# A change to a kernel

A Trainium2 kernel in raw Bass. Each change is traced through the code before it is run; then its result is given, and at the end why.

## The inputs

From the reference program:

~~~python
D_MODEL = 1024
BATCH = 1
SEQ = 256
DEPTH = 2
D_FF = 2816
RWKV_HEADS = 8
RWKV_HEAD_DIM = 64
RWKV_WIDTH = RWKV_HEADS * RWKV_HEAD_DIM
RWKV_DECAY_RANK = 32
RWKV_A_RANK = 32
RWKV_GATE_RANK = 96
MLSTM_HEADS = 4
MLSTM_HEAD_DIM = 128
MLSTM_WIDTH = MLSTM_HEADS * MLSTM_HEAD_DIM
MLSTM_CONV = 4
MLSTM_CHUNK = 128
RWKV_COLS = 3 * RWKV_WIDTH + RWKV_DECAY_RANK + RWKV_A_RANK + RWKV_GATE_RANK
MLSTM_COLS = 4 * MLSTM_WIDTH + 2 * MLSTM_HEADS
GATE_COLS = 2 * D_MODEL
N_IN = RWKV_COLS + MLSTM_COLS + GATE_COLS
RMS_EPS = 1e-6
RWKV_GN_EPS = 64e-5
MLSTM_NORM_EPS = 1e-5
L2_EPS = 1e-12
kernel_name = 'hybrid_rwkv7_mlstm_macaron_adaln'
~~~

The reference program's inputs, by name, type and shape:

~~~text
x: float32 [1, 256, 1024]
c: float32 [1, 1024]
ada_w: float32 [2, 1024, 9216]
ada_b: float32 [2, 9216]
norm_g: float32 [2, 3, 1024]
ffn_w_in: float32 [2, 2, 1024, 5632]
ffn_w_out: float32 [2, 2, 2816, 1024]
mix_w_in: float32 [2, 1024, 5800]
rwkv_mu: float32 [2, 1696]
rwkv_w0: float32 [2, 512]
rwkv_w_up: float32 [2, 32, 512]
rwkv_a0: float32 [2, 512]
rwkv_a_up: float32 [2, 32, 512]
rwkv_g_up: float32 [2, 96, 512]
rwkv_k_k: float32 [2, 512]
rwkv_k_a: float32 [2, 512]
rwkv_r_k: float32 [2, 8, 64]
rwkv_ln_g: float32 [2, 512]
rwkv_ln_b: float32 [2, 512]
mlstm_conv_w: float32 [2, 4, 1024]
mlstm_conv_b: float32 [2, 1024]
mlstm_gate_b: float32 [2, 8]
mlstm_ln_g: float32 [2, 512]
branch_w_rwkv: float32 [2, 512, 1024]
branch_w_mlstm: float32 [2, 512, 1024]
mix_w_out: float32 [2, 1024, 1024]
final_g: float32 [1024]
~~~

## The kernel

This version passes the check below. Parts that the changes do not touch are left out, as marked.

~~~python
from contextlib import ExitStack
import numpy as np
import concourse.bass as bass
from concourse import mybir
F32 = mybir.dt.float32
ALU = mybir.AluOpType
ACT = mybir.ActivationFunctionType
AXX = mybir.AxisListType.X
P = 128
D = 1024
KT = D // P
T = 256
# ... lines 13 to 23 left out
NH = 4
# ... lines 25 to 51 left out
USES = NC + N_MIX + NC
FFN_FILL, FFN_CELLS = [2] * PAIRS_FF + [1] * PAIRS_FF, [4] * PAIRS_FF + [2] * PAIRS_FF
FILL = FFN_FILL + [len(b) for b in PROJ] + [2] * KT + [1] * 4 + [1] * 4 + FFN_FILL
CELLS = FFN_CELLS + [3] * (N_PROJ + KT + 4) + [2] * 4 + FFN_CELLS
HELD_FROM, HELD_TO = NC + 4, U_BRANCH + 2
def ring_places():
    last, places, held, had = [-1] * RING_CELLS, [], [], []
# ... lines 59 to 62 left out
    for u in range(DEPTH * USES):
# ... lines 64 to 70 left out
        size = CELLS[u % USES]
# ... lines 72 to 82 left out
    i, at = PAIR_NAMES.index(label), 2 if buffers else 1
# ... lines 84 to 123 left out
    before, done = 0.0, []
# ... lines 125 to 147 left out
    def step(self, label=None, layer=None):
        self.count += 1
        if label is not None:
            key = (self.layer if layer is None else layer, label)
            assert key not in self.labels, key
            self.labels[key] = self.count
        return self.sem, 1
    def close(self):
        self.numbers[self.name] = self.labels
    def at(self, l, label):
        if self.known is None:
            return self.sem, 1
        return self.sem, self.known[(l, label)]
    def last(self, l=None):
        return self.sem, self.count
def trunk(nc, numbers, x_in, c_in, ada_w, ada_b, norm_g, ffn_w_in, ffn_w_out, mix_w_in, rwkv_mu, rwkv_w0,
          rwkv_w_up, rwkv_a0, rwkv_a_up, rwkv_g_up, rwkv_k_k, rwkv_k_a, rwkv_r_k, rwkv_ln_g, rwkv_ln_b,
          conv_w, conv_b, gate_b, mlstm_ln_g, branch_r, branch_m, w_out, final_g, out):
    with ExitStack() as ctx:
        def sb(name, shape):
            return ctx.enter_context(nc.sbuf_tensor(name, shape, F32))
        def sem(name):
            return ctx.enter_context(nc.semaphore(name))
        def view(flat, *shape):
            names = "abcd"[:len(shape)]
            return flat.rearrange("p (" + " ".join(names) + ") -> p " + " ".join(names),
                                  **dict(zip(names, shape)))
# ... lines 175 to 199 left out
        up_g = sb("up_g", [96, RW])
        ident = sb("ident", [P, P])
        ones = sb("ones", [P, T])
# ... lines 203 to 208 stand in the diff
        reset = sb("reset", [P, T])
        eps = sb("eps", [P, 4])
        raw = sb("raw", [P, 12, T + 1])
        raw_wa = sb("raw_wa", [100, T + 1])
        raw_g = sb("raw_g", [96, T + 1])
        low_wa = sb("low_wa", [64, T])
        low_g = sb("low_g", [96, T])
        y_both = sb("y_both", [P, 8, T])
        nle = sb("nle", [P, 8])
# ... lines 218 to 224 stand in the diff
        def carve(*shape):
            size = int(np.prod(shape))
            flat = arena[:, taken[0]:taken[0] + size]
            taken[0] += size
# ... lines 229 to 254 left out
        rows_m = carve(6, T)
        wk = carve(4, P)
        c_aug = carve(NH, 129)
        q_in = carve(4, P)
        prep = taken[0]
        v_aug = carve(TT, NH, 129)
        sig_o = carve(4, T)
        e_t = carve(8, P)
        qk = view(qk_flat, 8, T)
        taken[0] = prep
        sw, cum, aa, kk, kp, d_neg = (carve(2, T) for n in range(6))
# ... lines 266 to 291 left out
        ps = ctx.enter_context(nc.psum_tensor("ps", [P, 8, 512], F32))
        def quad(b):
            return view(ps[:, b, :], 4, P)
        def duo(b):
            return view(ps[:, b, :], 2, T)
# ... lines 297 to 318 left out
        PE = Steps("pe_done", numbers, sem("pe_done"))
        DV = Steps("dve_done", numbers, sem("dve_done"))
        AC = Steps("act_done", numbers, sem("act_done"))
        PO = Steps("pool_done", numbers, sem("pool_done"))
        def slot(l, use, size=SLOT):
# ... lines 324 to 372 left out
        def _(sp):
# ... lines 374 to 380 left out
            def ffn(l, half):
                win = ffn_w_in[l:l + 1, half, :, :].rearrange("a (k p) (g n) -> p (a k) g n", p=P, g=2)
                for p in range(PAIRS_FF):
                    use, col = up_use(half, p), 2 * P * p
                    room(l, use)
                    rows = slice(KT // 2 if l == half == p == 0 else 0, KT)
                    for g in range(2):
                        sp.dma_start(up_weights(l, half, p)[:, rows, g, :], win[:, rows, g, col:col + 2 * P])\
                          .then_inc(full_of(l, use), 16)
                for p in range(PAIRS_FF):
                    use, row = down_use(half, p), 2 * P * p
                    room(l, use)
                    sp.dma_start(view(slot(l, use, 2048), 2, D),
                                 ffn_w_out[l:l + 1, half, row:row + 2 * P, :].rearrange("a (c p) n -> p (a c) n", p=P))\
# ... lines 395 to 405 left out
            for l in range(DEPTH):
# ... lines 407 to 409 left out
                for b, pieces in enumerate(PROJ):
# ... lines 411 to 416 left out
                for ct in range(KT):
                    use = U_GATES + ct
                    room(l, use)
                    for n, col in enumerate((C_GR, C_GM)):
                        sp.dma_start(view(slot(l, use, 2048), 2, 8, P)[:, n],
                                     win[:, :, col + ct * P:col + ct * P + P]).then_inc(full_of(l, use), 16)
                for n in range(4):
                    use = U_BRANCH + n
                    cols = slice(n % 2 * 512, n % 2 * 512 + 512)
# ... lines 426 to 428 left out
                    sp.dma_start(view(slot(l, use, 2048), 4, 512),
                                 (branch_m, branch_r)[n // 2][ll, :, cols].rearrange("a (k p) n -> p (a k) n", p=P))\
# ... lines 431 to 445 left out
        def _(po):
            def fill(tile, value, label=None):
                if PO.last(None)[1]:
                    po.wait_ge(*PO.last(None))
                po.memset(tile, value).then_inc(*PO.step(label))
            def keep(tile, op, base, pattern, cm, other, label=None):
                po.wait_ge(*PO.last(None))
                po.affine_select(out=tile, in_=tile, compare_op=op, fill=other, base=base,
                                 pattern=pattern, channel_multiplier=cm).then_inc(*PO.step(label))
            for u in range(2):
                po.dma_start(ada_stage[:, u], first_rows(0, u)).then_inc(ada_full[u], 16)
            fill(ident[:, :], 0.0)
            keep(ident[:, :], ALU.not_equal, 0, [[-1, P]], 1, 1.0, "ident")
            fill(ones[:, :], 1.0, "ones")
            for n, value in enumerate((RMS_EPS, GN_EPS, ML_EPS, float(np.log(2.0 ** 8)))):
                fill(eps[:, n:n + 1], value, "eps" if n == 3 else None)
            fill(spread[:, :], 0.0)
            for q in range(4):
                keep(spread[:, :], ALU.not_equal, -32 * q, [[-1, 32]], 1, 1.0, "spread" if q == 3 else None)
            fill(rows_b[:, :], 0.0, "rows_b")
            fill(cols_m[:, :], 0.0)
            fill(raw[:, :, 0:1], 0.0)
            fill(raw_wa[:, 0:1], 0.0)
# ... lines 469 to 471 left out
            fill(headsum[:, :], 1.0)
            keep(headsum[:, 64:128], ALU.is_ge, -64, [[0, 64]], 1, 0.0)
            keep(headsum[:, 0:64], ALU.is_ge, 63, [[0, 64]], -1, 0.0)
# ... lines 475 to 480 stand in the diff
                v = view(tile, P // size, size)
                keep(v, ALU.is_ge, 0, [[-size, P // size], [0, size]], 1, 0.0)
                keep(v, ALU.is_ge, size - 1, [[size, P // size], [0, size]], -1, 0.0)
            def of_chunks(tile):
                for c in range(2):
                    po.wait_ge(*PO.last(None))
                    rows = slice(64 * c, 64 * c + 64)
                    po.tensor_copy(tile[rows, :], full[rows, rows]).then_inc(*PO.step())
            full = y_r[:, 0, 0:P]
            for n, (size, first) in enumerate(((16, 1), (64, 0), (64, 1), (64, 0))):
                fill(full, 1.0)
                keep(full, ALU.is_ge, -first, [[1, P]], -1, 0.0)
                diagonal_blocks(full, size)
                of_chunks(mask_t[:, n, :])
            for n, size in enumerate((16, 32, 64)):
                fill(full, 1.0)
                keep(full, ALU.is_ge, -1, [[-1, P]], 1, 0.0)
                diagonal_blocks(full, size)
                of_chunks(mask_n[:, n, :])
            for n in (2, 1):
                po.wait_ge(*PO.last(None))
                po.tensor_tensor(mask_n[:, n, :], mask_n[:, n, :], mask_n[:, n - 1, :], ALU.subtract)\
                  .then_inc(*PO.step("constants" if n == 1 else None))
            for l in range(DEPTH):
                for half in range(2):
                    for n, (layer, col) in enumerate(ada_blocks(l, half)):
                        for h in range(UNITS):
                            v = ADA_BEFORE[l, half] * UNITS + n * UNITS + h
                            po.wait_ge(ada_done, 4 * (v + 1) if v < 2 else 16 + 2 * (v - 1))
                            if v == 0:
                                po.wait_ge(*landed(0, up_use(0, 1)))
                            if half and n == 0:
                                po.wait_ge(*DV.at(l, "merge 3"))
                            po.dma_start(wide_stage(v), unit_rows(layer, col, h)).then_inc(ada_full[v % 2], 16)
            PO.close()
        @block.scalar
        def _(ac):
            def act(out_, in_, func, label=None, **kw):
                nc.scalar.activation(out_, in_, func, **kw).then_inc(*AC.step(label))
            def scaled_ahead(l, name):
                for k in range(KT):
                    if k % 2 == 0:
                        ac.wait_ge(*DV.at(l, f"x {name} {k // 2}"))
                    act(scaled[:, k, 0:T], x[:, k, :], ACT.Identity, f"scaled {name} {k}", scale=scale_c[:, k:k + 1])
# ... lines 525 to 527 left out
            def root(l, name):
                ac.wait_ge(*PE.at(l, f"sum {name}"))
                act(rs[:, :], ps[:, 6, 0:T], ACT.Ln, scale=1.0 / D, bias=eps[:, 0:1])
                ac.wait_ge(*AC.last())
                act(rs[:, :], rs[:, :], ACT.Exp, f"rs {name}", scale=-0.5)
            def modulated(l, name, tiles=(0, 1, 2, 4, 6)):
                for k in tiles:
                    ac.wait_ge(*DV.at(l, f"normed {name} {max(k, k // 2 * 2 + (k > 1))}"))
                    act(hT[:, k, :], hT[:, k, :], ACT.Identity, f"hT {name} {k}",
                        scale=scale_c[:, k:k + 1], bias=shift_c[:, k:k + 1])
# ... lines 538 to 541 left out
            def ffn(l, half, before):
                nc.scalar.preload_act_table(ACT.Silu)
                for s in range(STEPS):
# ... lines 545 to 568 left out
                    nc.scalar.activation(part[:, 0, :], ps[:, bank_x, 0:256], ACT.Copy).then_inc(x_copied, 1)
# ... lines 570 to 572 left out
                    nc.scalar.activation(part[:, 1, :], ps[:, bank_x, 0:256], ACT.Copy).then_inc(x_copied, 1)
                    ac.wait_ge(z_products, 2 * i + 1)
                    nc.scalar.activation(part[:, 2, :], ps[:, bank_z, 0:256], ACT.Copy).then_inc(z_copied, 1)
                    ac.wait_ge(x_products, 3 * i + 3)
                    nc.scalar.activation(part[:, 3, :], ps[:, bank_x, 0:256], ACT.Copy).then_inc(x_copied, 1)
                gates_of(l, half, PAIRS_FF - 1)
                ac.wait_ge(*PE.at(l, f"P1 {half}"))
                act(quarters[:, 0, :, 0, :], quad(0), ACT.Copy, f"P1 {half}")
# ... lines 581 to 583 left out
            def params_of(l, first=0, end=N_PARAM_DMAS):
                def rows(src):
                    return src.rearrange("a (r p) -> (a r) p", p=P)
                ll = slice(l, l + 1)
                params = (
                    (rows_a[R_ADA:R_ADA + 72, :], rows(ada_b[ll, :])),
                    (rows_a[R_NORM:R_NORM + 24, :], norm_g[ll, :, :].rearrange("a n (r p) -> (a n r) p", p=P)),
                    (rows_b[RB_MU:RB_MU + 12, :], rows(rwkv_mu[ll, 0:C_WA])),
                    (rows_b[RB_MUWA:RB_MUWA + 1, 0:64], rwkv_mu[ll, C_WA:C_G]),
                    (rows_b[RB_MUG:RB_MUG + 1, 0:96], rwkv_mu[ll, C_G:C_Q]),
                    (rows_b[RB_W0:RB_W0 + 4, :], rows(rwkv_w0[ll, :])),
                    (rows_b[RB_A0:RB_A0 + 4, :], rows(rwkv_a0[ll, :])),
                    (rows_b[RB_KK:RB_KK + 4, :], rows(rwkv_k_k[ll, :])),
                    (rows_b[RB_KA:RB_KA + 4, :], rows(rwkv_k_a[ll, :])),
                    (rows_b[RB_RK:RB_RK + 4, :], rwkv_r_k[ll, :, :].rearrange("a (r h) n -> (a r) (h n)", h=2)),
                    (rows_b[RB_LNG:RB_LNG + 4, :], rows(rwkv_ln_g[ll, :])),
                    (rows_b[RB_LNB:RB_LNB + 4, :], rows(rwkv_ln_b[ll, :])),
                    (rows_b[RB_CW:RB_CW + 32, :], conv_w[ll, :, :].rearrange("a w (r p) -> (a w r) p", p=P)),
                    (rows_b[RB_CB:RB_CB + 8, :], rows(conv_b[ll, :])),
                    (rows_b[RB_MLG:RB_MLG + 4, :], rows(mlstm_ln_g[ll, :])),
# ... lines 604 to 612 left out
            for t in range(TT):
                for n in range(2):
                    ac.wait_ge(*PE.at(None, f"x turned {t} {n}"))
                    act(x[:, 4 * n:4 * n + 4, t * P:t * P + P], quad(2 * t + n), ACT.Copy, f"x {t} {n}")
# ... lines 617 to 621 left out
            for n in range(2):
                ac.wait_ge(*PE.at(None, f"row {n}"))
                act(xn[0:1, n, 0:BLOCK], ps[0:1, n, :], ACT.Copy, f"row {n}")
                ac.wait_ge(*DV.at(None, f"factors {n}"))
                modulated(None, "start", ((0, 1, 2), (4, 6))[n])
            ac.wait_ge(*PO.at(None, "rows_b"))
            for l in range(DEPTH):
                AC.layer = l
                ffn(l, 0, (l - 1, "half 1") if l else (None, "start"))
                ac.wait_ge(*PO.at(None, "constants"))
# ... lines 632 to 634 left out
                def raw_tiles(first, bank, label):
                    ac.wait_ge(*PE.at(l, label))
                    act(raw[:, first:first + 2, 1:T + 1], duo(bank), ACT.Copy, label)
                def conv_tiles(first, bank, label):
                    ac.wait_ge(*PE.at(l, label))
                    act(conv_in[:, first:first + 2, 3:T + 3], duo(bank), ACT.Copy, label)
                def first_of(label):
# ... lines 642 to 645 left out
                    act(parts_of(label)[1], ps[:, bank, 0:P], ACT.Copy, f"{label} first")
                def gates(place):
                    for s in gate_steps(place):
                        if s % 16 == 15:
                            ct = s // 16
                            ac.wait_ge(*PE.at(l, f"gates {ct}"))
                            act(branch_gates[:, ct], duo(GATE_BANK[ct]), ACT.Sigmoid, f"gates {ct}")
                def sigmoids(g):
                    ac.wait_ge(*PE.at(l, f"up w {g}"))
                    ac.wait_ge(*PE.at(l, f"up {g}"))
                    for n, (dst, rows) in enumerate(((sw, RB_W0), (aa, RB_A0))):
                        for q in range(2):
                            p = 2 * g + q
                            act(dst[:, q, :], duo(6 + n)[:, q, :], ACT.Sigmoid, f"sigmoids {g}" if n and q else None,
                                bias=par_b[:, rows + p:rows + p + 1])
                    for q in range(2):
# ... lines 662 to 664 left out
                        act(kk[:, q, :], raw[:, 4 + p, 1:T + 1], ACT.Square, f"kk squared {g}" if q else None,
                            scale=par_b[:, RB_KK + p:RB_KK + p + 1])
                def decays(g):
                    ac.wait_ge(*DV.at(l, f"cum {g}"))
                    act(d_neg[:, :, :], cum[:, :, :], ACT.Exp, scale=DECAY)
                    act(sw[:, :, :], sw[:, :, :], ACT.Exp, scale=-DECAY)
                    act(pend[:, g, :], nle[:, :], ACT.Exp)
                    ac.wait_ge(*AC.last())
                    act(cum[:, :, :], cum[:, :, :], ACT.Exp, f"decays {g}", scale=-DECAY)
                    ac.wait_ge(*DV.at(l, f"kk floor {g}"))
                    act(kk[:, :, :], kk[:, :, :], ACT.Ln, scale=2.0 ** 16)
                    ac.wait_ge(*AC.last())
                    act(kk[:, :, :], kk[:, :, :], ACT.Exp, f"kk norm {g}", scale=-0.5, bias=eps[:, 3:4])
                ac.wait_ge(*PE.at(l, "low rank"))
                act(raw_wa[:, 1:T + 1], ps[0:100, 1, 0:256], ACT.Identity, "low rank w",
                    bias=par_b[0:100, RB_BI:RB_BI + 1])
                act(raw_g[:, 1:T + 1], ps[0:96, 1, 256:512], ACT.Copy, "low rank")
                ac.wait_ge(*PE.at(l, "k 0"))
# ... lines 683 to 692 stand in the diff
                act(R[:, fa, :], R[:, fa, :], ACT.Exp, scale=-1.0)
                ac.wait_ge(*AC.last(l))
                act(R[:, fa, :], R[:, fa, :], ACT.Ln, "ln f", bias=1.0)
                first_of("k 1")
                ac.wait_ge(*DV.at(l, "m rows"))
                act(R[:, en, :], R[:, en, :], ACT.Exp, scale=-1.0)
                act(R[:, wi, 0:P], R[:, c_, 0:P], ACT.Exp, bias=tiny[:, 1:2])
                act(R[:, wi, P:T], R[:, m_, P:T], ACT.Exp, "m exps", scale=-1.0, bias=tiny[:, 2:3])
# ... lines 701 to 716 left out
                act(e_t[:, :, :], e_t[:, :, :], ACT.Exp, "e")
                ac.wait_ge(*DV.at(l, "convolved"))
                act(qk[:, :, :], qk[:, :, :], ACT.Silu, "qk ready")
                ac.wait_ge(*PE.at(l, "o 0"))
                act(sig_o[:, 0:2, :], duo(0), ACT.Sigmoid, "o 0")
# ... lines 722 to 728 stand in the diff
                ac.wait_ge(*PE.at(l, "o 1"))
                act(sig_o[:, 2:4, :], duo(1), ACT.Sigmoid, "o 1")
                first_of("gates 0")
                ac.wait_ge(*DV.at(l, "m variance"))
                act(stat[:, 1, 0:8], stat[:, 1, 0:8], ACT.Sqrt, "m deviation", scale=1.0 / P, bias=eps[:, 2:3])
# ... lines 734 to 739 left out
                for g in range(2):
# ... lines 741 to 743 left out
                    for name, dst, bank in (("v", v_tm, 0), ("a", az, 2), ("b", b_tm, 1), ("k", k_tm, 3)):
                        ac.wait_ge(*PE.at(l, f"turned {name} {g}"))
                        if name == "a":
                            act(az[:, :, 0:64], view(ps[:, bank, :], 8, 64), ACT.Copy, f"turned a {g}")
                        else:
                            act(dst[:, :, :, :], view(ps[:, bank, :], 2, 2, P), ACT.Copy, f"turned {name} {g}")
                    gates(f"masks {g} b")
                    def copy(label, dst, bank):
                        for n in range(2):
                            four = slice(4 * n, 4 * n + 4)
                            ac.wait_ge(*PE.at(l, f"{label} {g} {n}"))
                            act(dst[:, four, :], view(ps[:, 3 * n + bank, 0:256], 4, 64), ACT.Copy, f"{label} {g} {n}")
# ... lines 756 to 761 left out
                    act(az[:, :, 64:128], view(ps[:, 1, :], 8, 64), ACT.Copy, f"z0 {g}")
                    gates(f"inverse {g} b")
                    copy("g32", p2, 1)
                    if g:
                        ac.wait_ge(*DV.at(l, "r 0 variance"))
                        act(stat[:, 1, 0:8], stat[:, 1, 0:8], ACT.Sqrt, "r 0 deviation", scale=1.0 / 64,
# ... lines 768 to 771 left out
                    for n in range(2):
                        ac.wait_ge(*PE.at(l, f"uz {g} {n}"))
                        act(uz[:, 4 * n:4 * n + 4, :], quad(3 * n), ACT.Copy, f"uz {g} {n}")
                    ac.wait_ge(*PE.at(l, f"h {g}"))
                    h_c = h_s.rearrange("p (q c) n -> p c q n", q=2)
                    act(h_c[:, 0::2], view(ps[:, 4, 0:256], 2, 2, 64), ACT.Copy)
                    act(h_c[:, 1], view(ps[:, 5, 0:128], 2, 64), ACT.Copy, f"h {g}")
# ... lines 779 to 782 left out
                act(stat[:, 1, 0:8], stat[:, 1, 0:8], ACT.Sqrt, "r 1 deviation", scale=1.0 / 64, bias=eps[:, 1:2])
                gates("tail")
                for p in range(3):
# ... lines 786 to 788 left out
                    act(out_parts[:, 7, :], ps[:, 2 * p, 0:P], ACT.Copy, f"out first {p}")
# ... lines 790 to 805 left out
            act(rstd[:, :], ps[:, 0, 0:TT], ACT.Sqrt, "root", scale=1.0 / D, bias=eps[:, 0:1])
            ac.wait_ge(*DV.at("end", "rstd"))
            for t in range(TT):
                ac.wait_ge(*PE.at("end", f"x turned {t} 1"))
                act(xn[:, t, 512:1024], ps[:, END_BANKS[2 * t + 1], :], ACT.Identity, f"out {t} 1", scale=rstd[:, t:t + 1])
            AC.close()
        @block.vector
        def _(dv):
            V = nc.vector
            def link(l, ins, label=None):
                ins.then_inc(*DV.step(label))
                dv.wait_ge(*DV.last(l))
            def free(ins, label=None):
                ins.then_inc(*DV.step(label))
# ... lines 820 to 995 left out
            def token_sums(l, name):
                dv.wait_ge(*PO.at(None, "constants"))
# ... lines 998 to 1135 left out
            for l in range(DEPTH):
# ... lines 1137 to 1142 left out
                dv.wait_ge(*PO.at(None, "constants"))
# ... lines 1144 to 1167 left out
                def pair(label, dst):
# ... lines 1169 to 1177 left out
                    link(l, V.tensor_tensor(sums[:, 1:3, :], sums[:, 0:1, :].broadcast_to([P, 2, P]),
# ... lines 1179 to 1203 left out
                        shift(raw[:, i, 1:T + 1], raw[:, i, 0:T], par_b[:, RB_MU + i:RB_MU + i + 1],
                              raw[:, i, 1:T + 1], f"shifted {i}", shift_tmp[:, i % 2, :])
                def gate_rows():
                    dv.wait_ge(*AC.at(l, "ln f"))
# ... lines 1208 to 1221 stand in the diff
                def prep_first(g):
                    pair = slice(2 * g, 2 * g + 2)
                    bonus = sets[g][3][:, 0]
# ... lines 1225 to 1238 left out
                    for q in range(2):
                        p = 2 * g + q
                        free(V.scalar_tensor_tensor(bonus[:, q, :], raw[:, p, 1:T + 1], par_b[:, RB_RK + p:RB_RK + p + 1],
                                                    kp[:, q, :], ALU.mult, ALU.mult),
                             f"bonus weights {g}" if q else None)
                    dv.wait_ge(*PE.at(l, f"kk norm {g}"))
                    free(V.tensor_scalar(kk[:, :, :], duo(4), L2_EPS * L2_EPS, None, ALU.max), f"kk floor {g}")
                def prep_last(g):
                    ar, bt, kt, hats = sets[g]
                    pair = slice(2 * g, 2 * g + 2)
                    r_, k_, v_ = (raw[:, 4 * n + 2 * g:4 * n + 2 * g + 2, 1:T + 1] for n in range(3))
                    dv.wait_ge(*PE.at(l, f"bonus {g}"))
                    free(V.tensor_tensor(y_r[:, pair, :], duo(5), v_, ALU.mult), f"bonus {g}")
                    dv.wait_ge(*AC.at(l, f"kk norm {g}"))
                    for q in range(2):
                        p = 2 * g + q
                        free(V.scalar_tensor_tensor(kk[:, q, :], k_[:, q, :], par_b[:, RB_KK + p:RB_KK + p + 1],
                                                    kk[:, q, :], ALU.mult, ALU.mult))
                    dv.wait_ge(*DV.last(l))
                    link(l, V.tensor_tensor(aa[:, :, :], kk[:, :, :], aa[:, :, :], ALU.mult))
# ... lines 1259 to 1262 left out
                    chunk_end = pend[:, g, :].unsqueeze(2).broadcast_to([P, 8, 64])
                    free(V.tensor_tensor(bt[:, :, :], aa[:, :, :], d_neg[:, :, :], ALU.mult))
                    link(l, V.tensor_tensor(kt[:, :, :], kp[:, :, :], d_neg[:, :, :], ALU.mult))
                    free(V.scalar_tensor_tensor(ar[:, :, :, 0, :], by_tile(kk), -1.0, by_tile(sw), ALU.mult, ALU.mult))
# ... lines 1267 to 1269 left out
                def convolved(first, label=None):
                    if label is not None:
                        dv.wait_ge(*AC.at(l, label))
                    for i in (first, first + 1):
# ... lines 1274 to 1276 left out
                                                par_b[:, RB_CB + i:RB_CB + i + 1], ALU.mult, ALU.add))
                        for w in range(3):
                            link(l, V.scalar_tensor_tensor(qk[:, i, :], conv_in[:, i, w:w + T], tap(w), qk[:, i, :],
                                                           ALU.mult, ALU.add),
# ... lines 1281 to 1287 stand in the diff
                dv.wait_ge(*AC.at(l, "low rank"))
                shift(raw_wa[0:64, 1:T + 1], raw_wa[0:64, 0:T], par_b[0:64, RB_MUWA:RB_MUWA + 1], low_wa[:, :], None,
                      shift_tmp[0:64, 0, :])
                shift(raw_g[:, 1:T + 1], raw_g[:, 0:T], par_b[0:96, RB_MUG:RB_MUG + 1], low_g[:, :],
# ... lines 1292 to 1306 left out
                pair_sums("mk 1")
                conv_pair("mk 0", 4)
                prep_last(1)
                conv_pair("mk 1", 6)
# ... lines 1311 to 1322 stand in the diff
                for t in range(TT):
                    dv.wait_ge(*PE.at(l, f"mv {t}"))
                    free(V.tensor_copy(v_aug[:, t, :, 0:128], quad(2 + t)), f"mv {t}")
                dv.wait_ge(*AC.at(l, "e"))
                scale = float(P) ** -0.5
                for c in range(2):
                    dv.wait_ge(*PE.at(l, f"scores {c}"))
                    free(V.scalar_tensor_tensor(e_t[:, 4 * c:4 * c + 4, :], quad(4 + c), scale,
                                                e_t[:, 4 * c:4 * c + 4, :], ALU.mult, ALU.mult), f"weights {c}")
                dv.wait_ge(*PE.at(l, "inter spread"))
                free(V.scalar_tensor_tensor(q_in[:, :, :], quad(7), scale, qk[:, 0:4, P:T], ALU.mult, ALU.mult),
                     "q_in")
                pair_sums("gates 0")
                pair_sums("gates 1")
                dv.wait_ge(*PE.at(l, "num"))
                num = ps[:, 4:8, :].rearrange("p a (b c) -> p (a b) c", b=2)
# ... lines 1339 to 1345 stand in the diff
                    free(V.tensor_tensor(ym4[:, c], num[:, 4 * c:4 * c + 4, 0:128],
                                         stat[:, 2, 4 * c:4 * c + 4].unsqueeze(2).broadcast_to([P, 4, P]),
                                         ALU.mult), "num read" if c else None)
                dv.wait_ge(*DV.last(l))
# ... lines 1350 to 1353 left out
                for h in range(NH):
# ... lines 1355 to 1357 left out
                    free(V.scalar_tensor_tensor(y_m[:, h, :], duo(4 + h // 2)[:, h % 2, :],
# ... lines 1359 to 1361 left out
                for g in range(2):
# ... lines 1363 to 1367 left out
                    for q in range(2):
                        dv.wait_ge(*PE.at(l, f"m_t {g} {q}"))
                        for h in range(2):
                            free(V.tensor_tensor(m_t[:, 4 * q + h:4 * q + h + 3:2], view(ps[:, 2 * h + q, :], 2, 4, 64),
                                                 mask_t[:, :, :].unsqueeze(1).broadcast_to([P, 2, 4, 64]), ALU.mult),
                                 f"m_t {g} {2 * h + q}")
                    dv.wait_ge(*PE.at(l, f"m_n {g}"))
                    for m in range(3):
                        free(V.tensor_tensor(m_n[:, m].rearrange("p (e h) n -> p h e n", h=2),
                                             ps[:, 4:6, 0:256].rearrange("p h (e n) -> p h e n", n=64),
                                             mask_n[:, m, :].unsqueeze(1).unsqueeze(1).broadcast_to([P, 2, 4, 64]),
                                             ALU.mult), f"m_n {g} {m}")
                        if m == 0:
                            dv.wait_ge(*DV.at(l, f"m_t {g} 3"))
                            free(V.tensor_tensor(xt[:, :, :], m_t[:, :, 0, :],
                                                 ident2[:, :].unsqueeze(1).broadcast_to([P, 8, 64]), ALU.add),
# ... lines 1384 to 1404 left out
                    for size, label in ((32, "xt 8"), (64, "xt 32")):
                        for n in range(2):
                            grow(label, n)
                            dv.wait_ge(*DV.last(l))
                            flipped(f"x{size}", n, p2t, xt)
# ... lines 1410 to 1415 left out
                    free(V.tensor_tensor(view(diag.rearrange("p a b -> p (a b)"), 2, 2, 64),
                                         ident2[:, :].unsqueeze(1).unsqueeze(1).broadcast_to([P, 2, 2, 64]),
                                         view(pend[:, g, :], 2, 4)[:, :, 1:3].unsqueeze(3).broadcast_to([P, 2, 2, 64]),
# ... lines 1419 to 1440 left out
                for p in range(4):
                    scratch = y_tmp[:, p % 2, :]
                    dv.wait_ge(*PE.at(l, f"y turned {p // 2}"))
                    link(l, V.tensor_scalar(scratch, duo(2 * (p // 2))[:, p % 2, :], par_b[:, RB_LNG + p:RB_LNG + p + 1],
# ... lines 1445 to 1523 left out
        def _(pe):
            def mm(out_, lhsT, rhs, start=True, stop=True, **kw):
                return nc.tensor.matmul(out_, lhsT, rhs, start=start, stop=stop, **kw)
            def turn(out_, in_):
                n = in_.shape[0]
                return nc.tensor.transpose(out_, in_, ident[0:n, 0:n])
# ... lines 1530 to 1565 left out
            def ffn(l, half, name, before):
# ... lines 1567 to 1620 left out
                def last_sums():
# ... lines 1622 to 1630 left out
                    if half and l + 1 == DEPTH:
                        pe.wait_ge(g_full, 16)
                        turn(ps[:, 7, 128:136], rows_c[:, :]).then_inc(*PE.step("final column"))
# ... lines 1634 to 1680 left out
            pe.wait_ge(*PO.at(None, "ident"))
            turn(ps[:, 4, 0:8], rows_c[:, :]).then_inc(*PE.step("c columns"))
            pe.wait_ge(x_full, 16)
            pe.wait_ge(*PO.at(None, "spread"))
# ... lines 1685 to 1698 left out
            def row_columns(n, at):
                pe.wait_ge(*AC.at(None, f"row {n}"))
# ... lines 1701 to 1714 left out
            ada_row(0, 0, KT).then_inc(*PE.step("row 0"))
# ... lines 1716 to 1722 left out
            ada_row(1, 0, ROW_TILES).then_inc(*PE.step("row 1"))
# ... lines 1724 to 1730 left out
            for l in range(DEPTH):
                PE.layer = l
                ffn(l, 0, "half 0", (l - 1, "half 1") if l else (None, "start"))
                pe.wait_ge(*PO.at(None, "constants"))
# ... lines 1735 to 1739 left out
                def product(out_, w, cols, tokens=None, after=False):
                    for k in range(KT):
                        if after:
                            hT_ready(l, "half 0", k)
                        if tokens is None:
                            last = mm(out_, w[:, k, cols], hT[:, k, :], start=(k == 0), stop=(k == KT - 1))
                        else:
                            last = mm(out_, hT[:, k, tokens], w[:, k, cols], start=(k == 0), stop=(k == KT - 1))
# ... lines 1748 to 1751 left out
                def tile(bank, n, w, at, rows=P, label=None, after=False):
                    last = product(ps[0:rows, bank, n * 256:n * 256 + 256], w, slice(at, at + rows), after=after)
# ... lines 1754 to 1787 left out
                def gates(place):
                    for s in gate_steps(place):
# ... lines 1790 to 1796 left out
                        last = mm(duo(GATE_BANK[ct])[:, half, :], w[:, k, :], hT[:, k, :], start=(k == 0),
# ... lines 1798 to 1804 left out
                def r_up(g):
                    for q in range(2):
                        p = 2 * g + q
                        for n, rows in enumerate((slice(0, 32), slice(32, 64))):
                            last = mm(duo(6 + n)[:, q, :], up_wa[rows, p * P:p * P + P], low_wa[rows, :])
# ... lines 1810 to 1812 left out
                def kk_norm(g):
                    pe.wait_ge(*AC.at(l, f"kk squared {g}"))
                    mm(ps[:, 4, :], headsum[:, :], kk.rearrange("p q n -> p (q n)")).then_inc(*PE.step(f"kk norm {g}"))
                def bonus(g):
                    pe.wait_ge(*DV.at(l, f"bonus weights {g}"))
# ... lines 1818 to 1826 stand in the diff
                      lambda k: w[:, k, 2 * P:3 * P]).then_inc(*PE.step("proj 0"))
                owed[0] = True
                w = block_of(1)
                tile(1, 0, w, 0, rows=100, after=True)
                tile(1, 1, w, 128, rows=96, label="low rank")
                tile(0, 1, w, 224, label="k 0")
# ... lines 1833 to 1840 stand in the diff
                tile(0, 0, w, 256)
                owed[0] = True
                pe.wait_ge(*AC.at(l, "tanh"))
                pe.wait_ge(*DV.at(l, "low rank shifted"))
# ... lines 1845 to 1855 left out
                bonus(0)
# ... lines 1857 to 1869 left out
                pe.wait_ge(*DV.at(l, "kk floor 0"))
# ... lines 1871 to 1874 left out
                pe.wait_ge(*DV.at(l, "bonus 0"))
                bonus(1)
# ... lines 1877 to 1881 left out
                def values(half, at, *tiles):
                    for t in tiles:
                        last = product(ps[:, 2 + t, half * 256:half * 256 + 256], w, slice(at, at + 256),
                                       slice(t * P, t * P + P))
                        if half:
                            last.then_inc(*PE.step(f"mv {t}"))
                values(0, 128, 0, 1)
# ... lines 1889 to 1902 stand in the diff
                tile(0, 0, w, 256)
                owed[0] = True
                w = block_of(9)
                tile(0, 1, w, 0, label="o 0")
                pe.wait_ge(*AC.at(l, "qk ready"))
                pe.wait_ge(*DV.at(l, "e args"))
                pe.wait_ge(*DV.at(l, "kk floor 1"))
                for c in range(2):
                    for h in range(NH):
                        last = mm(quad(4 + c)[:, h, :], qk[:, 4 + h, c * P:c * P + P], qk[:, h, c * P:c * P + P])
                    last.then_inc(*PE.step(f"scores {c}"))
                for h in range(NH):
# ... lines 1915 to 1921 stand in the diff
                pe.wait_ge(*DV.at(l, "mv 0"))
                for h in range(NH):
                    if h % 2 == 0:
                        pe.wait_ge(*DV.at(l, f"weights {h // 2}"))
                    last = mm(duo(4 + h // 2)[:, h % 2, 0:129], wk[:, h, :], v_aug[:, 0, h, :])
# ... lines 1927 to 1933 left out
                for i in range(8):
                    c, h = divmod(i, NH)
                    dst = ps[:, 4 + i // 2, (i % 2) * 256:(i % 2) * 256 + 129]
                    last = mm(dst, e_t[:, i, :], v_aug[:, c, h, :], stop=(c == 0))
# ... lines 1938 to 1946 left out
                chunks = [slice(64 * c, 64 * c + 64) for c in range(2)]
                def turned_heads():
                    pe.wait_ge(*DV.at(l, "m normed"))
                    for h in range(NH):
                        for c in range(2):
                            last = turn(duo(4 + h // 2)[:, h % 2, c * P:c * P + P], yn_m[:, c, h * P:h * P + P])
                        if h % 2:
                            last.then_inc(*PE.step(f"y_m {h // 2}"))
                for g in range(2):
                    ar, bt, kt, hats = sets[g]
                    heads = [(q, t, h, slice(64 * h, 64 * h + 64)) for q in range(2) for t in range(TT)
                             for h in range(2)]
                    def tokens(t, c=None):
                        return slice(t * P, t * P + P) if c is None else slice(t * P + 64 * c, t * P + 64 * c + 64)
                    def turned(name, bank, source):
                        pe.wait_ge(*DV.at(l, f"m_t {g} {bank}"))
                        for n in range(4):
                            last = turn(ps[:, bank, n * P:n * P + P], source(n // 2, n % 2))
# ... lines 1965 to 1972 left out
                    for q in range(2):
                        for t in range(TT):
                            for n, src in enumerate((bt, kt)):
                                for h in range(2):
                                    for c in range(2):
                                        hh = slice(64 * h, 64 * h + 64)
# ... lines 1979 to 2223 left out
~~~

## The check

Each version is built for the chip and then run in the instruction-level simulator with its race detector on. The run must end, and the outputs must be finite and agree with the reference within bounds. A version can fail by a data race, a semaphore race, a deadlock, NaN or inf, wrong values, a read of memory that it has not written, or a refusal by the build. The simulator fills memory that was never written with NaN and refuses most reads of bytes that still belong to an earlier tile.

## Change 1, to the kernel above

~~~diff
--- before.py
+++ after.py
@@ -203,6 +203,7 @@
         headsum = sb("headsum", [P, P])
         spread = sb("spread", [P, 32])
         ident2 = sb("ident2", [P, 64])
+        quarters_of = sb("quarters_of", [P, P])
         mask_t = sb("mask_t", [P, 4, 64])
         mask_n = sb("mask_n", [P, 3, 64])
         neg_mask = sb("neg_mask", [P, P])
@@ -218,7 +219,7 @@
         pend = sb("pend", [P, 2, 8])
         stat = sb("stat", [P, 4, 16])
         cols_m = sb("cols_m", [P, 20])
-        tiny = sb("tiny", [4, 4])
+        tiny = sb("tiny", [P, 4])
         arena = sb("arena", [P, 16128])
         taken = [0]
         t_sums = view(y_both[:, :, :].rearrange("p a b -> p (a b)"), 4, 4, P)
@@ -475,6 +476,9 @@
             fill(ident2[:, :], 0.0)
             keep(ident2[:, :], ALU.not_equal, 0, [[-1, 64]], 1, 1.0)
             keep(ident2[:, :], ALU.not_equal, -64, [[-1, 64]], 1, 1.0)
+            po.wait_ge(*PO.last(None))
+            po.tensor_tensor(view(quarters_of[:, :], NH, 32), ident[:, 64:68].unsqueeze(2).broadcast_to([P, NH, 32]),
+                             ident[:, 96:100].unsqueeze(2).broadcast_to([P, NH, 32]), ALU.add).then_inc(*PO.step())
             fill(neg_mask[:, :], 0.0)
             keep(neg_mask[:, :], ALU.is_ge, 0, [[1, P]], -1, NEG)
             def diagonal_blocks(tile, size):
@@ -683,10 +687,10 @@
                 act(raw[:, 5, 1:T + 1], duo(0)[:, 1, :], ACT.Copy, "k 0")
                 c_, nm, wi, lf, en, m_ = range(6)
                 li, fp, fa = c_, nm, wi
-                R = rows_m[0:4]
+                R = rows_m
                 ac.wait_ge(*PE.at(l, "i f"))
-                act(R[:, li, :], ps[0:4, 5, 0:256], ACT.Copy)
-                act(R[:, fp, :], ps[0:4, 4, 0:256], ACT.Copy, "i f")
+                act(R[:, li, :], ps[:, 5, 0:256], ACT.Copy)
+                act(R[:, fp, :], ps[:, 4, 0:256], ACT.Copy, "i f")
                 ac.wait_ge(*AC.last(l))
                 act(R[:, fa, :], R[:, fp, :], ACT.Abs)
                 ac.wait_ge(*AC.last(l))
@@ -722,7 +726,7 @@
                 ac.wait_ge(*PE.at(l, "k turned"))
                 for h in range(NH):
                     act(wk[:, h, :], quad(6)[:, h, :], ACT.Copy, "wk" if h == 3 else None,
-                        scale=cols_m[:, 16 + h:17 + h])
+                        scale=cols_m[:, h:h + 1])
                 for b in range(2):
                     ac.wait_ge(*PE.at(l, f"state {b}"))
                     act(c_aug[:, 2 * b:2 * b + 2, :], duo(4 + b)[:, :, 0:129], ACT.Copy, f"state {b}")
@@ -1208,14 +1212,14 @@
                     link(l, V.scalar_tensor_tensor(R[:, lf, :], R[:, fp, :], 0.0, R[:, fa, :], ALU.min, ALU.subtract))
                     for c in range(2):
                         w = slice(c * P, c * P + P)
-                        link(l, V.tensor_tensor_scan(R[:, en, w], ones[0:4, w], R[:, lf, w], 0.0, ALU.mult, ALU.add))
+                        link(l, V.tensor_tensor_scan(R[:, en, w], ones[:, w], R[:, lf, w], 0.0, ALU.mult, ALU.add))
                     link(l, V.tensor_tensor(R[:, c_, :], R[:, li, :], R[:, en, :], ALU.subtract))
-                    link(l, V.tensor_tensor_scan(R[:, m_, 0:P], ones[0:4, 0:P], R[:, c_, 0:P], -3e38,
+                    link(l, V.tensor_tensor_scan(R[:, m_, 0:P], ones[:, 0:P], R[:, c_, 0:P], -3e38,
                                                  ALU.mult, ALU.max))
                     free(V.tensor_scalar(tiny[:, 1:2], R[:, m_, P - 1:P], -1.0, None, ALU.mult))
                     link(l, V.tensor_tensor(tiny[:, 0:1], R[:, m_, P - 1:P], R[:, en, P - 1:P], ALU.add))
                     free(V.tensor_copy(tiny[:, 2:3], tiny[:, 0:1]))
-                    link(l, V.tensor_tensor_scan(R[:, m_, P:T], ones[0:4, 0:P], R[:, c_, P:T], tiny[:, 0:1],
+                    link(l, V.tensor_tensor_scan(R[:, m_, P:T], ones[:, 0:P], R[:, c_, P:T], tiny[:, 0:1],
                                                  ALU.mult, ALU.max))
                     free(V.tensor_scalar(R[:, nm, :], R[:, m_, :], -1.0, None, ALU.mult))
                     link(l, V.tensor_tensor(R[:, en, :], R[:, en, :], R[:, m_, :], ALU.add), "m rows")
@@ -1281,7 +1285,7 @@
                                  "convolved" if i == 7 and w == 2 else None)
                 c_, nm, wi, lf, en, m_ = range(6)
                 li, fp, fa = c_, nm, wi
-                R = rows_m[0:4]
+                R = rows_m
                 shifted(0)
                 in_token_sums()
                 pair_sums("k 1")
@@ -1311,12 +1315,12 @@
                 convolved(2)
                 convolved(4)
                 dv.wait_ge(*PE.at(l, "m columns"))
-                link(l, V.tensor_copy(cols_m[:, :], ps[:, 5, 0:20]), "cols_m")
+                link(l, V.tensor_copy(cols_m[:, :], view(ps[:, 4:6, :].rearrange("p a b -> p (a b)"), 32, 32)[:, 12:32, 0]), "cols_m")
                 for c in range(2):
                     for h in range(NH):
                         free(V.scalar_tensor_tensor(
                             e_t[:, 4 * c + h, :], duo(6 + h // 2)[:, h % 2, c * P:c * P + P],
-                            cols_m[:, 4 * c + h:4 * c + h + 1], neg_mask[:, :], ALU.add, ALU.min),
+                            cols_m[:, 4 + 4 * c + h:5 + 4 * c + h], neg_mask[:, :], ALU.add, ALU.min),
                             "e args" if c == 1 and h == 3 else None)
                 convolved(6)
                 free(V.memset(v_aug[:, :, :, 128:129], 1.0))
@@ -1339,7 +1343,7 @@
                 den, size = stat[:, 3, 0:8], stat[:, 2, 0:8]
                 link(l, V.tensor_copy(den, num[:, :, 128:129].rearrange("p a b -> p (a b)")))
                 link(l, V.scalar_tensor_tensor(size, den, -1.0, den, ALU.mult, ALU.max))
-                link(l, V.tensor_tensor(size, size, cols_m[:, 8:16], ALU.max))
+                link(l, V.tensor_tensor(size, size, cols_m[:, 12:20], ALU.max))
                 link(l, V.reciprocal(stat[:, 2, 0:8], stat[:, 2, 0:8]))
                 ym4 = yn_m.rearrange("p a (b c) -> p a b c", b=4)
                 for c in range(2):
@@ -1818,9 +1822,10 @@
                     mm(ps[:, 5, :], headsum[:, :], sets[g][3][:, 0].rearrange("p q n -> p (q n)"))\
                         .then_inc(*PE.step(f"bonus {g}"))
                 c_, nm, wi, lf, en, m_ = range(6)
-                R = rows_m[0:4]
-                def head_rows(h):
-                    return ident[0:4, h:h + 1].broadcast_to([4, P])
+                R = rows_m
+                def head_rows(out_, h, row, cols):
+                    rows = slice(32 * h, 32 * h + 32)
+                    return mm(out_, spread[rows, 0:1].broadcast_to([32, P]), R[rows, row, cols])
                 sets = layer_sets[l]
                 w = block_of(0)
                 ahead(l, "half 0", lambda k: w[:, k, 0:P], lambda k: w[:, k, P:2 * P],
@@ -1833,8 +1838,9 @@
                 owed[0] = True
                 pe.wait_ge(*AC.at(l, "low rank w"))
                 pe.wait_ge(*DV.at(l, "proj 0"))
-                mm(ps[0:4, 5, 0:256], ident[64:68, 64:68], raw_wa[64:68, 1:T + 1])
-                mm(ps[0:4, 4, 0:256], ident[96:100, 96:100], raw_wa[96:100, 1:T + 1]).then_inc(*PE.step("i f"))
+                for bank, rows in ((5, slice(64, 68)), (4, slice(96, 100))):
+                    last = mm(ps[:, bank, 0:256], quarters_of[rows, :], raw_wa[rows, 1:T + 1])
+                last.then_inc(*PE.step("i f"))
                 pair("k 1")
                 w = block_of(2)
                 pe.wait_ge(*AC.at(l, "k 0"))
@@ -1889,14 +1895,15 @@
                 owed[0] = True
                 pe.wait_ge(*AC.at(l, "sigmoids 1"))
                 pe.wait_ge(*DV.at(l, "m rows"))
-                for h in range(NH):
-                    last = mm(duo(6 + h // 2)[:, h % 2, :], head_rows(h), R[:, nm, :])
+                for h in (0, 2, 1, 3):
+                    head_rows(duo(6 + h // 2)[:, h % 2, :], h, nm, slice(0, T))
                 w = block_of(8)
                 values(1, 0, 0)
                 pe.wait_ge(*AC.at(l, "m exps"))
                 pe.wait_ge(*DV.at(l, "bonus 1"))
-                for n, (row, c) in enumerate(((c_, 0), (c_, 1), (en, 0), (en, 1), (wi, 0))):
-                    last = mm(ps[:, 5, 4 * n:4 * n + 4], R[:, row, c * P:c * P + P], ident[0:4, 0:4])
+                pe.wait_ge(*DV.at(l, "kk floor 1"))
+                for n, (row, c) in enumerate(((wi, 0), (c_, 0), (c_, 1), (en, 0), (en, 1))):
+                    last = turn(quad(4 + (n + 3) // 4)[:, (n + 3) % 4, :], R[:, row, c * P:c * P + P])
                 last.then_inc(*PE.step("m columns"))
                 values(1, 0, 1)
                 pe.wait_ge(*DV.at(l, "mk 1"))
@@ -1915,7 +1922,7 @@
                     last = turn(quad(6)[:, h, :], qk[:, 4 + h, 0:P])
                 last.then_inc(*PE.step("k turned"))
                 for h in range(NH):
-                    last = mm(quad(7)[:, h, :], head_rows(h), R[:, wi, P:T])
+                    last = head_rows(quad(7)[:, h, :], h, wi, slice(P, T))
                 last.then_inc(*PE.step("inter spread"))
                 tile(1, 0, w, 128)
                 pe.wait_ge(*AC.at(l, "wk"))
~~~

### Trace

1. The hunks, in order.
- a. New SBUF tensor `quarters_of` [128, 128].
- b. `tiny` grows from [4, 4] to [128, 4].
- c. Pool: a `tensor_tensor` writes `quarters_of` from `ident[:, 64:68]` and `ident[:, 96:100]`, one more unlabelled `PO.step()`.
- d. ACT: `R = rows_m` (128 partitions); the copies read `ps[:, 5, 0:256]` and `ps[:, 4, 0:256]`.
- e. ACT: the `wk` scale moves to `cols_m[:, h:h + 1]`.
- f. DVE `gate_rows`: `ones[0:4]` becomes `ones[:]`.
- g. DVE: `R = rows_m`.
- h. DVE: `cols_m` is read through a view over banks 4 and 5; the `e_t` column index gains 4.
- i. DVE: `cols_m[:, 12:20]` for the denominator floor.
- j. PE: `head_rows` issues a matmul on partitions `32h:32h+32`.
- k. PE: "i f" matmuls write 128 partitions of banks 5 and 4.
- l. PE: the `nm` broadcast runs in order 0, 2, 1, 3 into banks 6 and 7; five transposes into banks 4 and 5; new wait on "kk floor 1".
- m. PE: "inter spread" uses the new `head_rows` into `quad(7)`.

2. Hunks a, b, c. Growth is 512 bytes per partition; `tiny` already reserved its 16 bytes on all partitions. `quarters_of[p, 32h + j] = ident[p, 64+h] + ident[p, 96+h]`, which is 1 for p = 64+h or p = 96+h. Is `ident` complete, and is the new write ordered? `po.wait_ge(*PO.last(None))` precedes it, and the following `fill(neg_mask...)` waits on `PO.last` again. PE reads it after `pe.wait_ge(*PO.at(None, "constants"))`, a later step in the chain. `PO.at` looks counts up by label, so the extra step shifts the later label "constants" and the waits on it together.

3. Hunk k. For bank 5, `out[32h+j, t] = sum over r of quarters_of[64+r, 32h+j] * raw_wa[64+r, t] = raw_wa[64+h, t]`. Bank 4 gives `raw_wa[96+h, t]`. Head h now sits on partitions 32h to 32h+31. Both operands start on partition 64 or 96, and the output on 0. The two matmuls are different row tiles but go to banks 5 and 4, so they share no bank. Do partitions 4 to 127 still have a reader? The waits are "low rank w" and DVE "proj 0"; what "proj 0" reads is left out. Columns 0:256 of those banks on partitions 0:4 were guarded by these waits before, and the printed readers of banks 4 and 5 read all partitions at once.

4. Hunks d, f, g. All 128 partitions of `ps[:, 5, 0:256]` and `ps[:, 4, 0:256]` are written by step 3 before "i f". Rows of `R`: li and fp by the copies, fa by `Abs`, lf, en, c_, m_, nm by `gate_rows`, wi by the two `Exp`. Each is written on 128 partitions before its read. `tiny` columns 0, 1, 2 are written in `gate_rows` before "m rows". `ones` is [128, 256], and both inputs of each scan start in quadrant 0. `rows_m` is carved before `prep`, so the prep tiles do not alias it; the carves of lines 229 to 254 are left out.

5. Hunk j. `keep(spread, not_equal, -32*q, [[-1, 32]], 1, 1.0)` puts 1 where p − 32q − j = 0. Column 0 is therefore 1 on partitions 0, 32, 64, 96. `spread[32h:32h+32, 0:1]` broadcast to [32, 128] selects the first row, so `out[m, t] = R[32h, row, t]`, the value of head h. The arithmetic matches the old selection. The contraction is now 32 rows starting at partition 32h, and the Trainium skill, "TensorE: Matmul & The Clock Gate", states that the row tile follows the operands' start partition and that matmuls in distinct row groups run concurrently, starting about 4 ns apart.

6. Hunk l, transposes and indices. n = 0: `quad(4)[:, 3]` gets wi chunk 0. n = 1 to 4: `quad(5)[:, 0..3]` get c_ 0, c_ 1, en 0, en 1. The view splits 1024 columns into 32 blocks of 32; block 12 starts at column 384 of bank 4. Blocks 12 to 15 are wi heads 0 to 3, 16 to 23 are c_, 24 to 31 are en. So `cols_m[0:4]` = wi, `[4:12]` = c_, `[12:20]` = en, which agrees with hunks e, h and i (c = 1, h = 3 gives column 11). Every byte read was written by the transposes. Bank 4's reader `tensor_scalar(kk, duo(4), ...)` is covered by the new wait on "kk floor 1"; bank 5's by "bonus 1". The later scores into banks 4 and 5 wait on "e args", which follows the linked `cols_m` copy. That closes the reuse on both sides.

7. Hunk l, the `nm` broadcast. Is "e args" still covered now that `last` is dropped? It never carried an increment; "m columns" comes later on PE, and matmuls complete in program order. The banks:
- h = 0: row tile 0, bank 6, columns 0:256.
- h = 2: row tile 64, bank 7, columns 0:256.
- h = 1: row tile 32, bank 6, columns 256:512.
- h = 3: row tile 96, bank 7, columns 256:512.

Neighbours alternate banks, but h = 0 and h = 1 share bank 6 on all four quadrants with one matmul between them and no wait. Each streams 256 columns, far longer than the few nanoseconds between starts, so they can overlap. The same holds for h = 2 and h = 3 in bank 7.

8. Hunk m. Trips: h = 0 writes `quad(7)[:, 0]` from row tile 0, h = 1 `quad(7)[:, 1]` from row tile 32, h = 2 from 64, h = 3 from 96. All four outputs lie in bank 7, on 128 partitions, 128 fp32 columns each. Between them stands no `pe.wait_ge` and no increment; only the last carries `then_inc(*PE.step("inter spread"))`. Before the change all four used `ident[0:4, ...]` and `R = rows_m[0:4]`, one row tile. The Trainium skill, "PSUM — Partial Sum Buffer", states that different row tiles may not access the same bank at the same time, that software must synchronise them, and that two such writes into one bank and quadrant raise the collision error from 4 fp32 columns up. Disjoint columns do not help, since the guard is by bank and quadrant. Program order fixes the order of start and end, not the absence of overlap. This is an unguarded bank conflict between adjacent instructions.

9. Neighbours of hunk m. The "k turned" transposes before it write bank 6, and `tile(1, 0, w, 128)` after it writes bank 1. `R[:, wi, P:T]` is covered by the earlier wait on "m exps". No further conflict there.

10. Weighing. Indices, values and first writes close in steps 2 to 6, and no wait was removed. The operands start on partitions 0, 32, 64, 96 as the tile rule asks, so a refusal at build does not follow from the printed lines. Two places remain, both of one kind: the `nm` broadcast of step 7, reached first, where same-bank row tiles are separated by a single matmul, and "inter spread" of step 8, where four row tiles write bank 7 back to back on every schedule. The forecast is a PSUM bank conflict between TensorE row tiles in layer 0, at step 7 if the gap of one matmul does not count as separation, otherwise at step 8.

Verdict before the run: it fails with a data race (chance of passing: 27 in 100).

### Result

The version failed with a data race.

~~~text
PsumBankConflict: PSUM bank conflict (core 0): PE WRITE(ps) and the earlier PE WRITE(ps) both use PSUM bank 6, partitions 0-31, and nothing orders them: the earlier instruction is PE instruction #1222 and engine PE is only synchronized with PE instructions through #1176. PSUM collision: two Tensor Engine matmuls from different row tiles (stationary operands at SBUF partitions 0 and 32, tiling mode 32x128) write the same PSUM bank quadrant (partitions 0-127 and 0-127) without ordering. The PE array runs different row tiles of one tiling mode concurrently; on trn2 this is NRT error 1004 (PSUM_COLLISION) at 4 or more fp32 columns per matmul and silently wrong sums at 1-2 columns.
Prior Instruction I-6862 :  PE Matmult wait:S[dve_done]>=160 out=[dt.float32@ps_set+3072:[[4096, 128], [1, 256]]] in=[dt.float32@arena_set+10008:[[16128, 32], [1, 256]], dt.float32@spread_set:[[32, 32], [0, 128]]] start_tensor_calc=True stop_tensor_calc=True tile_size=(32, 128) tile_position=(0, 0) 
Current Instruction I-6864 :  PE Matmult out=[dt.float32@ps_set+3328:[[4096, 128], [1, 256]]] in=[dt.float32@arena_set+526104:[[16128, 32], [1, 256]], dt.float32@spread_set+1024:[[32, 32], [0, 128]]] start_tensor_calc=True stop_tensor_calc=True tile_size=(32, 128) tile_position=(32, 0) 
~~~

## Trying a fix

Step 7 found this fault. PE instruction #1222 is I-6862, a `head_rows` matmul at `tile_position=(0, 0)`; I-6864 is at `(32, 0)`. They are h = 0 and h = 1 in bank 6. Step 8's "inter spread" has the same slip, so the helper itself is mended.

~~~diff
--- before.py
+++ after.py
@@ -1825,6 +1825,5 @@
                 R = rows_m
                 def head_rows(out_, h, row, cols):
-                    rows = slice(32 * h, 32 * h + 32)
-                    return mm(out_, spread[rows, 0:1].broadcast_to([32, P]), R[rows, row, cols])
+                    return mm(out_, ident[:, 32 * h:32 * h + 1].broadcast_to([P, P]), R[:, row, cols])
                 sets = layer_sets[l]
                 w = block_of(0)
~~~

Column 32h of `ident` is 1 only on partition 32h, so each broadcast still picks head h. All calls now contract 128 rows from partition 0, so neither bank 6 nor bank 7 gets two row tiles. Every row of `R` is written on 128 partitions, so zero weights meet no unwritten bytes. No wait or count moves. The remaining risk is a fault behind the first one, in the transposes, the `cols_m` view or layer 1. Chance of passing: 88 in 100.

The patched version passed the check.

The run confirms that one edit in `head_rows` closes both places, bank 6 and 7 in the `nm` broadcast and bank 7 in "inter spread"; the patched version was not run on a chip. The patch cures the fault, since one row tile is left; no wait is added. It gives up the 32-row contraction and with it the overlap of row tiles in different banks. The layout of `R`, the transposes and the `cols_m` view stay.

## Why change 1 failed

The rule comes from the Trainium skill, "PSUM — Partial Sum Buffer": different row tiles may not write one bank at once, and software must synchronise them. Each matmul writes 256 columns, and for 4 or more the message gives NRT error 1004 on trn2 (not run on a chip). Before the change `ident[0:4, h:h + 1]` and `rows_m[0:4]` took all heads from partitions 0:4, one row tile, so queue order was enough.

The trace in hindsight. Steps 7 and 8 decided it, and both hold. The result settles the doubt left in step 10: one matmul in between is no separation. The four row tiles in bank 7 at step 8 were not reached in the failing run; the patched version does not have them. Step 3 rested on left-out lines for what "proj 0" reads, and step 4 on the left-out carves; the patch touches neither, and the patched version passed with both as they were.

To carry over. When a change moves matmul operands to partition slices in different row tiles, list row tile, tiling mode, PSUM bank and output quadrants for each matmul issued without a wait between: two row tiles of one tiling mode that write one bank in the same 32-partition quadrant need a wait or an explicit drain between them, or separate banks, or a return to one row tile; a matmul into another bank between them, or disjoint columns, does not separate them.
